# A change to a kernel

A Trainium2 kernel in Tile. Each change is traced through the code before it is run; then its result is given, and at the end why.

## The inputs

From the reference program:

~~~python
D_MODEL = 1024
BATCH = 1
SEQ = 1024
DEPTH = 1
N_META = 16
GRID_W = 64
HEAD_DIM = 64
N_Q_HEADS = 8
N_KV_HEADS = 2
GQA_GROUP = N_Q_HEADS // N_KV_HEADS
ATTN_WIDTH = N_Q_HEADS * HEAD_DIM
KV_WIDTH = N_KV_HEADS * HEAD_DIM
FOURIER_GROUPS = 8
FOURIER_GROUP_DIM = 64
FOURIER_WIDTH = FOURIER_GROUPS * FOURIER_GROUP_DIM
MIX_WIDTH = FOURIER_WIDTH + ATTN_WIDTH
IN_WIDTH = 2 * FOURIER_WIDTH + ATTN_WIDTH + 2 * KV_WIDTH + ATTN_WIDTH
SPLIT_POINTS = (FOURIER_WIDTH, 2 * FOURIER_WIDTH, 2 * FOURIER_WIDTH + ATTN_WIDTH,
                2 * FOURIER_WIDTH + ATTN_WIDTH + KV_WIDTH,
                2 * FOURIER_WIDTH + ATTN_WIDTH + 2 * KV_WIDTH)
Q_BLOCK = 128
ROPE_THETA = 10000.0
AXIS_ROT_DIM = HEAD_DIM // 2
AXIS_N_FREQ = AXIS_ROT_DIM // 2
EPS = 1e-6
PLE_DIM = 256
D_MIX = D_MODEL
RET_HEADS = 4
RET_HEAD_DIM = 128
RET_WIDTH = RET_HEADS * RET_HEAD_DIM
RET_CHUNK = 128
MLA_HEADS = 8
MLA_NOPE_DIM = 64
MLA_ROPE_DIM = 32
MLA_V_DIM = 64
MLA_Q_LORA = 384
def setup_inputs(seed=0):
    out = dict(first_inputs(seed))
    for name, value in second_inputs(seed + 1).items():
        if name != "x":
            out[name + "_2"] = value
    return out
def setup_inputs(seed=0):
    import zlib
    import numpy as np
    out = dict(_drawn_inputs(seed))
    spreads = {}
    factors = {'b_fmix': 3.725,
     'q_norm_g': 8.0,
     'k_norm_g': 8.0,
     'mla_q_norm_2': 7.703,
     'mla_kv_norm_2': 5.123,
     'ple_norm_2': 3.581,
     'b_ple_gate_2': 8.0,
     'ret_gn_w_2': 8.0}
    for name, (base, spread) in spreads.items():
        noise = np.random.default_rng([zlib.crc32(name.encode()), seed]).standard_normal(out[name].shape)
        drawn = base * np.exp(spread * noise) if base else spread * noise
        out[name] = __import__('jax').numpy.asarray(drawn.astype(out[name].dtype))
    for name, factor in factors.items():
        out[name] = (out[name] * factor).astype(out[name].dtype)
    return out
~~~

## The kernel

This version passes the check below. Parts that the changes do not touch are left out, as marked.

~~~python
# ... lines 1 to 3 stand in the diff
import concourse.bass as bass
from concourse import mybir
from concourse.masks import make_identity
F32 = mybir.dt.float32
F32R = mybir.dt.float32r
BF16 = mybir.dt.bfloat16
I32 = mybir.dt.int32
AF = mybir.ActivationFunctionType
ALU = mybir.AluOpType
AX = mybir.AxisListType
PSUM = bass.MemoryType.PSUM
DRAM = bass.MemoryType.DRAM
P = 128
D = 1024
S = 1024
NT = 8
META = 16
L = S + META
EPS = 1e-6
G_CHUNK = [math.exp(P * math.log(1.0 - 2.0 ** (-5.0 - h))) for h in range(4)]
TWO_PI = float(np.nextafter(np.float32(2 * math.pi), np.float32(0)))
def _turn_pieces(n):
    digits = 1591549430918953357688837633725143620344596457404564487476673440588967976342265351
    x = digits * (1 << 200) // 10 ** len(str(digits))
    out, pos = [], 200
    for _ in range(n):
        sh = max(x.bit_length() - 12, 0)
        top = x >> sh
        out.append(float(top) * 2.0 ** (sh - pos))
        x -= top << sh
    return out
TURN = _turn_pieces(6)
def as32(ap):
    return ap.bitcast(F32)
class Ctx:
    def __init__(self, tc, a, out, dbg):
        self.tc, self.nc, self.a, self.out, self.dbg = tc, tc.nc, a, out, dbg
    def setup(self, ctx):
        tc, nc = self.tc, self.nc
        self.cst = ctx.enter_context(tc.tile_pool(name="cst", bufs=1))
        self.dram = ctx.enter_context(tc.tile_pool(name="dram", bufs=1, space=DRAM))
        self.act = ctx.enter_context(tc.tile_pool(name="act", bufs=1, reuse_waits="tile"))
# ... lines 46 to 61 left out
        rows, m = ss.shape
# ... lines 63 to 68 left out
        rows = x.shape[0]
# ... lines 70 to 73 left out
    def transpose_split(self, src, rows, nk, psum, put):
        nc = self.nc
        for k0 in range(0, nk, 4):
            n = min(4, nk - k0)
            pt = psum.tile([P, 4, P], F32, tag="tr", name="pt")
# ... lines 79 to 85 left out
            nc.scalar.copy(out=hi, in_=pt[:, :n, :rows])
            nc.vector.tensor_sub(out=lo, in0=pt[:, :n, :rows], in1=as32(hi))
    def load_split(self, pool, src, k, c, bufs=2, tag="w"):
        nc = self.nc
        st = pool.tile([P, k, c], F32, tag=tag + "s", name="wst", bufs=2)
        nc.sync.dma_start(out=st, in_=src)
        return self.split(pool, st, k, c, bufs, tag)
# ... lines 93 to 103 left out
    def split(self, pool, st, k, c, bufs, tag="w"):
# ... lines 105 to 107 left out
        fs, fh, fl = (t.rearrange("p k c -> p (k c)") for t in (st, wh, wl))
        n = k * c
        for o in range(0, n, 1024):
            e = min(o + 1024, n)
            nc.scalar.copy(out=fh[:, o:e], in_=fs[:, o:e])
        for o in range(0, n, 512):
            e = min(o + 512, n)
            nc.gpsimd.tensor_sub(out=fl[:, o:e], in0=fs[:, o:e], in1=as32(fh[:, o:e]))
        return wh, wl
    def mm3(self, ps, sh, sl, mh, ml, first, last):
# ... lines 118 to 120 left out
        nc.tensor.matmul(ps, sl, mh, start=False, stop=last)
# ... lines 122 to 124 left out
def block_one(cx, xnT_out):
    tc, nc, a, dbg = cx.tc, cx.nc, cx.a, cx.dbg
    w_in = a["w_in"][0]
    with ExitStack() as es:
        UT = [cx.act_pair("ua"), cx.act_pair("ub")]
        right = es.enter_context(tc.tile_pool(name="b1r", bufs=1, side="right", reuse_waits="tile"))
        um = right.tile([P, 2, 8, META], F32R, name="um")
        agate = right.tile([P, 4, S], F32, name="agate")
# ... lines 133 to 137 left out
        with tc.tile_pool(name="p0", bufs=2, side="right", reuse_waits="tile") as xp, \
                tc.tile_pool(name="p0p", bufs=1, space=PSUM) as pp:
            gbc = xp.tile([P, D], F32, name="gbc", bufs=1)
            nc.scalar.dma_start(out=gbc, in_=a["norm_g"][0].partition_broadcast(P))
            for t in list(range(NT)) + [NT]:
                rows = P if t < NT else META
# ... lines 144 to 149 left out
                rs = cx.sumsq_rstd(xt, xn, xp, D)
                nc.vector.scalar_tensor_tensor(
                    out=xn, in0=xt, scalar=rs, in1=gbc[:rows], op0=ALU.mult, op1=ALU.mult
# ... lines 153 to 159 left out
        with tc.tile_pool(name="pe", bufs=1, side="right", reuse_waits="tile") as sp, \
                tc.tile_pool(name="pep", bufs=1, space=PSUM) as pp:
            ple_embed(cx, sp, pp)
            sincos_tables(cx, sp, cx.scd)
        with tc.tile_pool(name="p1w", bufs=1, reuse_waits="tile") as wp, \
                tc.tile_pool(name="p1", bufs=1, side="right", reuse_waits="tile") as sp, \
                tc.tile_pool(name="p1p", bufs=1, space=PSUM) as pp:
# ... lines 167 to 175 left out
            for pr in range(4):
                wh, wl = cx.load_split(wp, w_view(w_in, pr * P, (pr + 1) * P), 8, P)
                fT = sp.tile([P, L], F32, name="fT", bufs=1)
                for half in range(2):
# ... lines 180 to 182 left out
                    nc.scalar.copy(out=fT[:, META + half * 512:META + half * 512 + 512], in_=ps)
                ps = pp.tile([P, 512], F32, tag="mm", name="ps", bufs=3)
                for k in range(8):
                    cx.mm3(ps[:, :META], wh[:, k], wl[:, k], um[:, 0, k], um[:, 1, k], k == 0, k == 7)
                nc.scalar.copy(out=fT[:, :META], in_=ps[:, :META])
# ... lines 188 to 214 left out
                nc.scalar.copy(out=cw.rearrange("p a b -> p (a b)"), in_=ps[:, :256])
                z = sp.tile([87, 12, P], F32, name="z", bufs=1)
                for s in range(4):
                    ps = pp.tile([P, 512], F32, tag="mm", name="ps", bufs=3)
                    for kt in range(3):
                        nc.tensor.matmul(
                            ps[:87, kt * P:(kt + 1) * P],
                            eo[:, s, kt * 87:(kt + 1) * 87],
# ... lines 223 to 226 left out
                    nc.scalar.copy(
# ... lines 228 to 230 left out
                for s in (2, 3, 0, 1):
                    ps = pp.tile([P, 512], F32, tag="dft", name="dps", bufs=4)
                    for kt in range(3):
                        nc.tensor.matmul(
                            ps[:, :261], z[:, 3 * s + kt], tab[:, s, kt], start=(kt == 0), stop=(kt == 2)
# ... lines 236 to 239 left out
                nc.scalar.copy(out=bs[:, 0], in_=be)
                nc.scalar.copy(out=bs[:, 1], in_=bo)
# ... lines 242 to 255 left out
                for half in range(2):
                    hi, lo = mixF[0][half][:, pr], mixF[1][half][:, pr]
                    ys = y[:, half * 512:half * 512 + 512]
                    nc.scalar.copy(out=hi, in_=ys)
                    nc.vector.tensor_sub(out=lo, in0=ys, in1=as32(hi))
            for pr in range(4):
                gh, gl = cx.load_split(wp, w_view(w_in, 1792 + pr * P, 1792 + (pr + 1) * P), 8, P)
                for half in range(2):
# ... lines 264 to 266 left out
                    nc.scalar.activation(
                        out=agate[:, pr, half * 512:half * 512 + 512], in_=ps, func=AF.Silu
                    )
        right = es.enter_context(tc.tile_pool(name="b1q", bufs=1, side="right", reuse_waits="tile"))
        qf = right.tile([P, NT, 512], F32, name="qf")
        v2 = right.tile([P, NT + 1, 2, P], F32R, name="v2")
        ks = [right.tile([P, L], F32R, name=f"ks{j}") for j in range(2)]
        kl = [right.tile([65, L], F32R, name=f"kl{j}") for j in range(2)]
        with tc.tile_pool(name="p1bw", bufs=1, reuse_waits="tile") as wp, \
                tc.tile_pool(name="p1b", bufs=1, side="right", reuse_waits="tile") as sp, \
                tc.tile_pool(name="p1bp", bufs=1, space=PSUM) as pp:
# ... lines 278 to 310 left out
            def chunk(c0):
                W = [cx.load_split(wp, w_view(w_in, c0, c0 + 256, 4 * j, 4 * j + 4), 4, 256, 3)
                     for j in range(2)]
                def run(t):
                    rows = P if t < NT else META
                    ps = pp.tile([P, 256], F32, tag="mm", name="ps", bufs=5)[:rows]
                    for k in range(8):
                        if t < NT:
                            c = (t % 4) * P
                            sh, sl = u_hi(k, t // 4)[:, c:c + P], u_lo(k, t // 4)[:, c:c + P]
                        else:
                            sh, sl = um[:, 0, k], um[:, 1, k]
                        cx.mm3(ps, sh, sl, W[k // 4][0][:, k % 4], W[k // 4][1][:, k % 4], k == 0, k == 7)
# ... lines 324 to 326 left out
            kf = sp.tile([P, NT + 1, P], F32, name="kf")
            for j in range(2):
                nc.gpsimd.memset(as32(kl[j][64:65]), 1.0)
            for t in range(NT + 1):
                rows, ps = run(t)
                rope_norm(
                    ps[:, :P].rearrange("p (h d) -> p h d", h=2), tabs["k"], t, rows, 2,
                    kf[:rows, t].rearrange("p (h d) -> p h d", h=2),
                )
                pv = ps[:, P:].rearrange("p (h d) -> p h d", h=2)
                nc.scalar.copy(out=v2[:rows, t, :, 0:64], in_=pv)
                nc.vector.tensor_sub(
                    out=v2[:rows, t, :, 64:], in0=pv, in1=as32(v2[:rows, t, :, 0:64])
                )
            for t0 in (0, 4, 8):
                n = min(4, NT + 1 - t0)
                w = 512 if t0 < 8 else META
                pt = pp.tile([P, 512], F32, tag="tr", name="ptk", bufs=2)
                for i in range(n):
                    rows = P if t0 + i < NT else META
                    nc.tensor.transpose(
                        pt[:, i * P:i * P + rows], kf[:rows, t0 + i], cx.ident[:rows, :rows]
                    )
                sl = slice(t0 * P, t0 * P + w)
                for j in range(2):
                    r, o = 64 * j, 64 - 64 * j
                    nc.scalar.copy(out=ks[j][r:r + 64, sl], in_=pt[r:r + 64, :w])
                    nc.vector.tensor_copy(out=ks[j][o:o + 64, sl], in_=as32(ks[j][r:r + 64, sl]))
                    nc.vector.tensor_sub(
                        out=kl[j][0:64, sl], in0=pt[r:r + 64, :w], in1=as32(ks[j][r:r + 64, sl])
                    )
            for c in range(2):
                run = chunk(1024 + 256 * c)
                for t in range(NT):
                    rows, ps = run(t)
                    rope_norm(
                        ps.rearrange("p (h d) -> p h d", h=4), tabs["q"], t, rows, 4,
                        qf[:, t, 256 * c:256 * c + 256].rearrange("p (h d) -> p h d", h=4),
                    )
        mixA = cx.act_pair("ma")
        with tc.tile_pool(name="p2", bufs=1, reuse_waits="tile") as sp, \
                tc.tile_pool(name="p2p", bufs=1, space=PSUM) as pp:
            zc = [sp.tile([P, NT, 65], F32, name=f"zc{i}") for i in range(2)]
# ... lines 370 to 379 stand in the diff
                    for i in range(4):
                        nc.tensor.transpose(
                            pt[:64, i * P:(i + 1) * P], qf[:, half * 4 + i, h * 64:(h + 1) * 64], cx.ident
# ... lines 383 to 393 stand in the diff
                    nc.tensor.matmul(
# ... lines 395 to 400 stand in the diff
                        nc.tensor.matmul(
                            mx[:, j], qb[0:64, t * P:(t + 1) * P], ks[kv][0:64, j * 512:j * 512 + 512],
                            start=True, stop=True,
                        )
# ... lines 405 to 410 stand in the diff
                )
                for half in range(2):
                    pc = pp.tile([P, 512], F32, tag="tr", name="pc", bufs=1)
# ... lines 414 to 455 stand in the diff
            tc.tile_pool(name="p3", bufs=1, side="right", reuse_waits="tile") as sp, \
            tc.tile_pool(name="p3p", bufs=1, space=PSUM) as pp:
        W = [cx.load_split(wp, w_view(w_out, 0, D, 2 * j, 2 * j + 2), 2, D, bufs=4) for j in range(4)]
        gf = sp.tile([P, D], F32, name="gf")
        nc.scalar.dma_start(out=gf, in_=a["final_g"].partition_broadcast(P))
        gm = sp.tile([P, D], F32, name="gm")
        nc.scalar.dma_start(out=gm, in_=a["pre_mix_norm_2"][0].partition_broadcast(P))
        for t in range(NT):
            half, c = t // 4, (t % 4) * P
            hx = sp.tile([P, D], F32, name="hx", bufs=3)
            nc.sync.dma_start(out=hx, in_=a["x"][0, t * P:(t + 1) * P])
            for n in range(2):
                ns = slice(n * 512, n * 512 + 512)
                ps = pp.tile([P, 512], F32, tag="mm", name="ps", bufs=4)
                for k in range(8):
                    m = mix[k // 4]
                    cx.mm3(
                        ps, m[0][half][:, k % 4, c:c + P], m[1][half][:, k % 4, c:c + P],
                        W[k // 2][0][:, k % 2, ns], W[k // 2][1][:, k % 2, ns], k == 0, k == 7,
                    )
                nc.vector.tensor_add(out=hx[:, ns], in0=ps, in1=hx[:, ns])
            x1 = sp.tile([P, D], F32, name="x1", bufs=2)
            rs = cx.sumsq_rstd(hx, x1, sp, D)
            nc.vector.scalar_tensor_tensor(out=x1, in0=hx, scalar=rs, in1=gf, op0=ALU.mult, op1=ALU.mult)
            nc.scalar.dma_start(out=cx.x1d[t * P:(t + 1) * P], in_=x1)
            xn = hx
            rs = cx.sumsq_rstd(x1, xn, sp, D)
            nc.vector.scalar_tensor_tensor(out=xn, in0=x1, scalar=rs, in1=gm, op0=ALU.mult, op1=ALU.mult)
            cx.alloc_half(xnT_out, t, "xn")
            def put(k0, n):
                return tuple(xnT_out[k0 // 4][p][half][:, :, c:c + P] for p in range(2))
            cx.transpose_split(xn, P, 8, pp_tr(pp), put)
def sincos_tables(cx, pool, sc):
    nc, a = cx.nc, cx.a
    n = NT * 80
    pi = pool.tile([P, NT], I32, name="posi")
    nc.scalar.dma_start(out=pi, in_=a["positions_2"][0].rearrange("(t p) -> p t", p=P))
    pf = pool.tile([P, NT], F32, name="posf")
    nc.vector.tensor_copy(out=pf, in_=pi)
    inv = pool.tile([P, 80], F32, name="inv")
    nc.scalar.dma_start(out=inv, in_=a["c_inv"].partition_broadcast(P))
    ang = pool.tile([P, NT, 80], F32, name="ang")
    nc.vector.tensor_mul(
        out=ang, in0=pf[:, :, None].to_broadcast([P, NT, 80]),
        in1=inv[:, None, :].to_broadcast([P, NT, 80]),
    )
    ang = ang.rearrange("p t f -> p (t f)")
    ah = pool.tile([P, n], F32R, name="angh")
    nc.vector.tensor_copy(out=ah, in_=ang)
    nc.vector.tensor_sub(out=ang, in0=ang, in1=as32(ah))
    acc = pool.tile([P, n], F32, name="turn")
    ki = pool.tile([P, n], I32, name="ki")
    fr = pool.tile([P, n], F32, name="fr")
    first = True
    for c in TURN:
        for part in (as32(ah), ang):
            nc.vector.tensor_scalar(out=ki, in0=part, scalar1=c, scalar2=None, op0=ALU.mult)
            nc.vector.scalar_tensor_tensor(
                out=acc if first else fr, in0=part, scalar=c, in1=ki, op0=ALU.mult, op1=ALU.subtract
            )
            if not first:
                nc.vector.tensor_add(out=acc, in0=acc, in1=fr)
            first = False
    for i in range(2):
        tb = fr
        nc.vector.tensor_scalar(
            out=tb, in0=acc, scalar1=0.25 if i == 0 else 0.0, scalar2=None, op0=ALU.add
        )
        kr = pool.tile([P, n], F32, name="kr")
        nc.vector.tensor_scalar(out=kr, in0=tb, scalar1=12582912.0, scalar2=None, op0=ALU.add)
        nc.vector.tensor_scalar(out=kr, in0=kr, scalar1=-12582912.0, scalar2=None, op0=ALU.add)
        nc.vector.tensor_sub(out=kr, in0=tb, in1=kr)
        nc.scalar.activation(out=kr, in_=kr, func=AF.Sin, scale=TWO_PI)
        nc.sync.dma_start(out=sc[:, i].rearrange("p t f -> p (t f)"), in_=kr)
def retention(cx, xnT, mixR, sc):
# ... lines 531 to 537 stand in the diff
        nc.gpsimd.tensor_scalar(
            out=cs[:, 2], in0=cs[:, 1], scalar1=-1.0, scalar2=None, op0=ALU.mult
        )
        dm = sp.tile([P, 4, P], F32, name="dm", bufs=1)
        nc.scalar.dma_start(out=dm, in_=a["c_decay"])
        dv = sp.tile([P, 4, 3], F32, name="dv", bufs=1)
        nc.scalar.dma_start(out=dv, in_=a["c_decay_cols"])
        gn = sp.tile([P, 4], F32, name="gn", bufs=1)
        nc.scalar.dma_start(out=gn, in_=a["ret_gn_w_2"][0].rearrange("(h p) -> p h", p=P))
        for h in range(4):
            W = []
            for j in range(2):
                st = wp.tile([P, 4, 4, P], F32, tag="ws", name="wst", bufs=2)
                for q in range(4):
                    nc.sync.dma_start(
                        out=st[:, :, q], in_=w_view(w, 512 * q + P * h, 512 * q + P * h + P, 4 * j, 4 * j + 4)
                    )
                W.append(cx.split(wp, st.rearrange("p k q c -> p k (q c)"), 4, 512, 3))
            R = None
            for t in range(NT):
                half, c = t // 4, (t % 4) * P
                ps = pp.tile([P, 4, P], F32, tag="mm", name="ps", bufs=3)
                pf = ps.rearrange("p q c -> p (q c)")
                for k in range(8):
                    x = xnT[k // 4]
                    cx.mm3(
                        pf, x[0][half][:, k % 4, c:c + P], x[1][half][:, k % 4, c:c + P],
                        W[k // 4][0][:, k % 4], W[k // 4][1][:, k % 4], k == 0, k == 7,
                    )
                sg = sp.tile([P, P], F32, name="sg")
                nc.scalar.activation(out=sg, in_=ps[:, 3], func=AF.Silu)
                v = sp.tile([P, P], F32, name="v")
                nc.scalar.copy(out=v, in_=ps[:, 2])
                x4 = ps[:, 0:2].rearrange("p q (a f) -> p q a f", a=2)
                t1 = sp.tile([P, 2, 2, 64], F32, name="t1")
                t2 = sp.tile([P, 2, 2, 64], F32, name="t2")
                nc.vector.tensor_mul(
# ... lines 575 to 589 left out
                pt = pp.tile([P, 2, P], F32, tag="tr", name="pt", bufs=1)
# ... lines 591 to 593 left out
                nc.scalar.copy(out=qkT, in_=pt)
# ... lines 595 to 602 left out
                if t < NT - 1:
                    nc.tensor.matmul(pu[:, 1], kz, v, start=True, stop=True)
                    Rn = sp.tile([P, P], F32, name="R")
                    if t == 0:
                        nc.scalar.copy(out=Rn, in_=pu[:, 1])
# ... lines 608 to 616 left out
                rs = sp.tile([P, 1], F32, name="rs")
                nc.gpsimd.tensor_scalar(
                    out=rs, in0=mv[:, 1:2], scalar1=dv[:, h, 2:3], scalar2=EPS, op0=ALU.mult, op1=ALU.add
                )
                nc.gpsimd.tensor_tensor(out=rs, in0=rs, in1=cx.mhalf[:, 0:1], op=ALU.pow)
                nc.gpsimd.tensor_mul(out=rs, in0=rs, in1=dv[:, h, 1:2])
                y = sp.tile([P, P], F32, name="y")
                nc.vector.tensor_scalar(
                    out=y, in0=po, scalar1=mv[:, 0:1], scalar2=rs, op0=ALU.subtract, op1=ALU.mult
# ... lines 626 to 630 left out
                nc.scalar.activation(out=hi, in_=py, func=AF.Copy, scale=gn[:, h:h + 1])
                nc.vector.scalar_tensor_tensor(
                    out=lo, in0=py, scalar=gn[:, h:h + 1], in1=as32(hi), op0=ALU.mult, op1=ALU.subtract
# ... lines 634 to 643 left out
def mla_project(cx, xnT, sc, qd, kd, vd):
    tc, nc, a = cx.tc, cx.nc, cx.a
    w = a["w_in_2"][0]
    with tc.tile_pool(name="ct", bufs=1, side="right", reuse_waits="tile") as cp, \
            tc.tile_pool(name="cpp", bufs=1, space=PSUM) as pp:
# ... lines 649 to 651 left out
        with tc.tile_pool(name="lw", bufs=1, reuse_waits="tile") as wp, \
                tc.tile_pool(name="ls", bufs=2, side="right", reuse_waits="tile") as sp:
# ... lines 654 to 662 left out
            for t in range(NT):
# ... lines 664 to 673 left out
                nc.scalar.copy(out=ct.rearrange("p (n c) -> p n c", n=2), in_=ps[:, :, :336])
                cn = sp.tile([P, 640], F32, name="cn")
                for i, (o, n) in enumerate(((0, 384), (384, 256))):
                    rs = cx.sumsq_rstd(ct[:, o:o + n], cn[:, o:o + n], sp, n)
                    nc.vector.scalar_tensor_tensor(
                        out=cn[:, o:o + n], in0=ct[:, o:o + n], scalar=rs, in1=g[:, o:o + n],
# ... lines 680 to 689 left out
            for half in range(2):
                kT = sp.tile([32, 512], F32, name="kT", bufs=1)
                pt = pp.tile([P, 4, P], F32, tag="tr", name="pt", bufs=2)
                for i in range(4):
                    nc.tensor.transpose(pt[:32, i], kr[:, 4 * half + i], cx.ident)
                nc.scalar.copy(out=kT, in_=pt[:32].rearrange("p a b -> p (a b)"))
                nc.sync.dma_start(out=kd[512:544, half * 512:half * 512 + 512], in_=kT)
        with tc.tile_pool(name="uw", bufs=1, reuse_waits="tile") as wp, \
                tc.tile_pool(name="us", bufs=2, side="right", reuse_waits="tile") as sp:
            wk_, wv_ = (a["w_ukv_2"][0].rearrange("(k p) (h j d) -> j p k h d", p=P, j=2, d=64)[j] for j in range(2))
            def load_kv(src):
                st = wp.tile([P, 2, 8, 64], F32, tag="us", name="ust", bufs=2)
                for k in range(2):
                    nc.sync.dma_start(out=st[:, k], in_=src[:, k])
                return cx.split(wp, st.rearrange("p k h d -> p k (h d)"), 2, 512, 2, tag="u")
            wk = load_kv(wk_)
            wv = load_kv(wv_)
            for pr in range(4):
                kt = sp.tile([P, S], F32, name="kt", bufs=1)
                for half in range(2):
                    hs = slice(half * 512, half * 512 + 512)
                    ps = pp.tile([P, 512], F32, tag="mm2", name="pk", bufs=2)
                    for k in range(2):
                        cs_ = slice(pr * P, pr * P + P)
# ... lines 714 to 717 left out
                    nc.scalar.copy(out=kt[:, hs], in_=ps)
                nc.sync.dma_start(out=kd[pr * P:pr * P + P], in_=kt)
            for t in range(NT):
                ts_ = slice(t * P, t * P + P)
                ps = pp.tile([P, 512], F32, tag="mm2", name="pv", bufs=2)
# ... lines 723 to 727 left out
                nc.scalar.copy(out=vt, in_=ps)
                nc.sync.dma_start(out=vd[:, t], in_=vt)
            for g in range(2):
                wq = cx.load_split(wp, w_view(a["w_uq_2"][0], 384 * g, 384 * g + 384), 3, 384, 1, tag="q")
                for th in range(2):
                    qs = sp.tile([P, 4, 384], F32, name="qs", bufs=2)
                    for i in range(4):
                        t = 4 * th + i
                        ts_ = slice(t * P, t * P + P)
# ... lines 737 to 742 left out
                        nc.scalar.copy(out=qs[:, i], in_=ps)
                    qv = qs.rearrange("p t (h d) -> p t h d", h=4)
                    tl = slice(4 * th, 4 * th + 4)
# ... lines 746 to 749 left out
                    nc.sync.dma_start(out=qd[:, tl, 384 * g:384 * g + 384], in_=qs)
def mla_attend(cx, mixM, qd, kd, vd):
    tc, nc, a = cx.tc, cx.nc, cx.a
    scale = 1.0 / math.sqrt(96.0)
    with tc.tile_pool(name="m", bufs=1, reuse_waits="tile") as sp, \
            tc.tile_pool(name="mp", bufs=1, space=PSUM) as pp:
        mk = sp.tile([P, 3, P], BF16, name="mk")
        mf = sp.tile([P, 3, P], F32, name="mf")
        nc.scalar.dma_start(out=mf, in_=a["c_mask"])
        nc.vector.tensor_copy(out=mk, in_=mf)
        idb = sp.tile([P, P], BF16, name="idb")
        nc.vector.tensor_copy(out=idb, in_=cx.ident)
        zc = [sp.tile([P, NT, 97], F32, name=f"zc{i}") for i in range(2)]
        for z in zc:
            nc.gpsimd.memset(z, 0.0)
        qp, ready = {}, {}
        def prep(h):
            if h % 2 == 0:
                qp[h // 2] = sp.tile([P, NT, 192], F32, name="qp", bufs=2)
                nc.sync.dma_start(out=qp[h // 2], in_=qd[:, :, 96 * h:96 * h + 192])
            q = qp[h // 2]
            kf = sp.tile([96, S], F32, name="kf", bufs=2)
            nc.sync.dma_start(out=kf[0:64], in_=kd[64 * h:64 * h + 64])
            nc.sync.dma_start(out=kf[64:96], in_=kd[512:544])
            vf = sp.tile([P, NT, 64], F32, name="vf", bufs=2)
            nc.sync.dma_start(out=vf, in_=vd[:, :, 64 * h:64 * h + 64])
            v2 = sp.tile([P, NT, P], F32R, name="v2", bufs=2)
            nc.scalar.copy(out=v2[:, :, 0:64], in_=vf)
            nc.gpsimd.tensor_sub(out=v2[:, :, 64:], in0=vf, in1=as32(v2[:, :, 0:64]))
            ks = cx.act.tile([P, 4, 512], F32R, tag="act", name="mks", bufs=12)
            ks = ks.rearrange("p (a b) c -> p a (b c)", a=2)
            kh, kl = ks[:, 0], ks[:, 1]
            nc.gpsimd.memset(as32(kh[96:97]), 1.0)
            for half in range(2):
                sl = slice(half * 512, half * 512 + 512)
                nc.scalar.copy(out=kh[:96, sl], in_=kf[:, sl])
                nc.gpsimd.tensor_sub(out=kl[:96, sl], in0=kf[:, sl], in1=as32(kh[:96, sl]))
# ... lines 787 to 792 stand in the diff
                pt = pp.tile([P, 512], F32, tag="tr", name="ptq", bufs=1)
                for i in range(4):
# ... lines 795 to 800 stand in the diff
                mx = pp.tile([P, 1024], F32, tag="mx", name="mx", bufs=1)
                for j in range(0, n, 512):
                    e = min(n, j + 512)
                    diag = e == n
                    nc.tensor.matmul(
                        mx[:, j:e], qh[:96, t * P:(t + 1) * P], kh[:96, j:e], start=True, stop=not diag
# ... lines 807 to 812 stand in the diff
                pc = pp.tile([P, 512], F32, tag="tr", name="pc", bufs=1)
# ... lines 814 to 858 stand in the diff
    for i in range(4):
        nc.tensor.matmul(
            pd[:, i:i + 1], acc[:, i * P:(i + 1) * P], cx.ones[:, 0:1], start=True, stop=True
        )
    r = 64 * (h % 2)
    o = 64 - r
    if h % 2 == 0:
        state[half] = (
            sp.tile([P, 4, 2], F32, tag="rc", name="rc", bufs=4),
            sp.tile([P, 512], F32, tag="ro", name="ro", bufs=3),
        )
    rc, ro = state[half]
    nc.vector.reciprocal(out=rc[:, :, h % 2], in_=pd)
    tmp = sp.tile([P, 512], F32, tag="tmp", name="tmp", bufs=1)
    nc.scalar.copy(out=tmp[r:r + 64], in_=pv[o:o + 64])
    nc.vector.tensor_add(out=ro[r:r + 64], in0=pv[r:r + 64], in1=tmp[r:r + 64])
    if h % 2 == 0:
        return
    rb = pp.tile([P, 512], F32, tag="tr", name="rb", bufs=1)
    rx = sp.tile([P, 4, 2, 64], F32, tag="rx", name="rx", bufs=1)
    nc.gpsimd.tensor_copy(out=rx, in_=rc[:, :, :, None].to_broadcast([P, 4, 2, 64]))
    for i in range(4):
        nc.tensor.matmul(
            rb[:, i * P:(i + 1) * P], rx[:, i].rearrange("p a b -> p (a b)"), cx.ident,
            start=True, stop=True,
        )
    gr = sp.tile([P, 512], F32, tag="gr", name="gr", bufs=1)
    if gate is None:
        nc.vector.tensor_mul(out=gr, in0=rb, in1=ro)
    else:
        nc.vector.tensor_mul(out=gr, in0=rb, in1=gate)
        nc.gpsimd.tensor_mul(out=gr, in0=gr, in1=ro)
    hi, lo = mix[0][half][:, h // 2], mix[1][half][:, h // 2]
    nc.scalar.copy(out=hi, in_=gr)
    nc.vector.tensor_sub(out=lo, in0=gr, in1=as32(hi))
def mixer_out(cx, mix, hnT):
    tc, nc, a = cx.tc, cx.nc, cx.a
    with tc.tile_pool(name="ow", bufs=1, reuse_waits="tile") as wp, \
            tc.tile_pool(name="os", bufs=1, side="right", reuse_waits="tile") as sp, \
            tc.tile_pool(name="op", bufs=1, space=PSUM) as pp:
        W = [cx.load_split(wp, w_view(a["w_o_2"][0], 0, D, 2 * j, 2 * j + 2), 2, D, bufs=4) for j in range(4)]
        gp, gf = cx.bcast(sp, a["post_mix_norm_2"][0], "gp"), cx.bcast(sp, a["pre_ffn_norm_2"][0], "gf")
        for t in range(NT):
# ... lines 902 to 905 left out
            for n in range(2):
                ns = slice(n * 512, n * 512 + 512)
# ... lines 908 to 914 left out
            rs = cx.sumsq_rstd(ps, y, sp, D)
            nc.vector.scalar_tensor_tensor(out=y, in0=ps, scalar=rs, in1=gp, op0=ALU.mult, op1=ALU.mult)
            nc.gpsimd.tensor_add(out=x1, in0=x1, in1=y)
            nc.scalar.dma_start(out=cx.x2d[t * P:(t + 1) * P], in_=x1)
            rs = cx.sumsq_rstd(x1, y, sp, D)
            nc.vector.scalar_tensor_tensor(out=y, in0=x1, scalar=rs, in1=gf, op0=ALU.mult, op1=ALU.mult)
# ... lines 921 to 925 left out
def ffn_and_ple(cx, hnT):
# ... lines 927 to 929 left out
    with tc.tile_pool(name="acc", bufs=1, side="right", reuse_waits="tile") as ap, \
            tc.tile_pool(name="fw", bufs=1, reuse_waits="tile") as wp:
        acc = [ap.tile([P, D], F32, name=f"acc{t}") for t in range(NT)]
        with tc.tile_pool(name="fs", bufs=1, side="right", reuse_waits="tile") as sp, \
                tc.tile_pool(name="fp", bufs=1, space=PSUM) as pp:
            gp = cx.bcast(sp, a["post_ffn_norm_2"][0], "gp")
            f0 = 0
            for gi, gn in enumerate(groups):
# ... lines 938 to 941 left out
                for i in range(gn):
# ... lines 943 to 947 left out
                    for half in range(2):
# ... lines 949 to 962 left out
                        nc.scalar.copy(out=hi, in_=s)
                        nc.vector.tensor_sub(out=lo, in0=s, in1=as32(hi))
                last = gi == len(groups) - 1
# ... lines 966 to 976 left out
                if not last:
                    for c in range(4):
                        wd = down(c)
                        cs = slice(256 * c, 256 * c + 256)
                        for t in range(NT):
                            ps = pp.tile([P, 256], F32, tag="dn", name="dn", bufs=2)
                            product(ps, wd, t)
                            if gi == 0:
                                nc.scalar.copy(out=acc[t][:, cs], in_=ps)
                            else:
                                nc.vector.tensor_add(out=acc[t][:, cs], in0=ps, in1=acc[t][:, cs])
                else:
                    wds = [down(c) for c in range(4)]
                    for t in range(NT):
                        x2 = sp.tile([P, D], F32, name="x2", bufs=2)
                        nc.sync.dma_start(out=x2, in_=cx.x2d[t * P:(t + 1) * P])
                        for c in range(4):
                            cs = slice(256 * c, 256 * c + 256)
                            ps = pp.tile([P, 256], F32, tag="dn", name="dn", bufs=2)
                            product(ps, wds[c], t)
                            nc.vector.tensor_add(out=acc[t][:, cs], in0=ps, in1=acc[t][:, cs])
                        y = sp.tile([P, D], F32, name="y", bufs=1)
                        rs = cx.sumsq_rstd(acc[t], y, sp, D)
                        nc.vector.scalar_tensor_tensor(
                            out=y, in0=acc[t], scalar=rs, in1=gp, op0=ALU.mult, op1=ALU.mult
                        )
                        nc.gpsimd.tensor_add(out=acc[t], in0=x2, in1=y)
                        cx.alloc_half(x3T, t, "x3")
                        half, c = t // 4, (t % 4) * P
                        cx.transpose_split(
                            acc[t], P, 8, pp_tr(pp, 1),
# ... lines 1008 to 1010 left out
        with tc.tile_pool(name="gs", bufs=1, side="right", reuse_waits="tile") as sp, \
                tc.tile_pool(name="gp", bufs=1, space=PSUM) as pp:
            bb = cx.bcast(sp, a["b_ple_gate_2"][0], "bb")
            for c in range(4):
                cs = slice(256 * c, 256 * c + 256)
# ... lines 1016 to 1019 left out
                for t in range(NT):
# ... lines 1021 to 1034 left out
                    nc.vector.tensor_add(out=g, in0=g, in1=acc[t][:, cs])
                    nc.sync.dma_start(out=out[0, t * P:(t + 1) * P, cs], in_=g)
def ple_embed(cx, sp, pp):
# ... lines 1038 to 1040 left out
    for t in range(NT):
# ... lines 1042 to 1046 left out
        for n in range(2):
            ns = slice(n * 512, n * 512 + 512)
# ... lines 1049 to 1051 left out
        rs = cx.sumsq_rstd(ps, e, sp, D)
        nc.vector.scalar_tensor_tensor(out=e, in0=ps, scalar=rs, in1=g, op0=ALU.mult, op1=ALU.mult)
        nc.scalar.dma_start(out=cx.ed[t * P:(t + 1) * P], in_=e)
class pp_tr:
    def __init__(self, pp, bufs=2):
        self.pp, self.bufs = pp, bufs
    def tile(self, shape, dt, tag, name):
        return self.pp.tile(shape, dt, tag=tag, name=name, bufs=self.bufs)
def consts():
# ... lines 1061 to 1075 left out
    for b in range(2):
        sl = slice(64 * b, 64 * b + 64)
        c64[sl, 0, sl] = np.cos(ang) * sc
        c64[sl, 1, sl] = np.sin(ang) * sc
# ... lines 1080 to 1110 left out
def body(tc, a, out, dbg=None):
    with ExitStack() as ctx:
        cx = Ctx(tc, a, out, dbg)
        cx.setup(ctx)
        cx.x1d = cx.dram.tile([S, D], F32, name="x1d")
        cx.x2d = cx.dram.tile([S, D], F32, name="x2d")
        cx.ed = cx.dram.tile([S, D], F32, name="ed")
        cx.scd = cx.dram.tile([P, 2, NT, 80], F32, name="scd")
# ... lines 1119 to 1126 left out
        mixM = cx.act_pair("mm")
        mla_attend(cx, mixM, qd, kd, vd)
        hnT = [[[None, None], [None, None]], [[None, None], [None, None]]]
        mixer_out(cx, [mixR, mixM], hnT)
# ... lines 1131 to 1156 left out
~~~

## The check

Each version is built for the chip and then run in the instruction-level simulator with its race detector on. The run must end, and the outputs must be finite and agree with the reference within bounds. A version can fail by a data race, a semaphore race, a deadlock, NaN or inf, wrong values, a read of memory that it has not written, or a refusal by the build. The simulator fills memory that was never written with NaN and refuses most reads of bytes that still belong to an earlier tile. Tile gives a tile its slot at its first write; tiles of one tag take their slots in the order in which the code first writes them, while other ready work may be reordered; a deadlock over slots is found when the kernel is built. The race detector takes semaphore waits and drains, with what follows from them, as order. Queue order serves between TensorE's matmuls and transposes, except in the row-tile case below; on another engine it does not order a compute instruction's write after an earlier compute instruction's read, whatever the distance. It also counts as data races, when nothing orders them, two engines on one PSUM bank and 32-partition quadrant, reads included; two matmuls from different row tiles of one tiling mode into one bank and quadrant; and two Pool instructions in which different Q7 cores both read or both write the same 16 partitions, the cores being counted from each operand's start partition. A wait on an engine's compute instruction covers its earlier compute instructions. Most reads of SBUF or PSUM bytes last written under another tensor's name are refused, padding included.

## Change 1, to the kernel above

~~~diff
--- before.py
+++ after.py
@@ -1,3 +1,4 @@
+TC_KW = dict(schedule_with_timeline_sim=True)
 import math
 from contextlib import ExitStack
 import numpy as np
@@ -370,10 +371,12 @@
             for z in zc:
                 nc.gpsimd.memset(z, 0.0)
             ready = {}
-            def q_prep(h):
+            def prep(h):
                 qs = cx.act.tile([P, 4, 512], F32R, tag="act", name="qs", bufs=12)
                 qs = qs.rearrange("p (a b) c -> p a (b c)", a=2)
                 qa, qb = ready[h] = (qs[:, 0], qs[0:65, 1])
+                kv = h // 4
+                z = zc[h % 2]
                 for half in range(2):
                     sl = slice(half * 512, half * 512 + 512)
                     pt = pp.tile([P, 512], F32, tag="tr", name="ptq", bufs=1)
@@ -383,11 +386,8 @@
                         )
                     nc.scalar.copy(out=qb[0:64, sl], in_=pt[:64])
                     nc.vector.tensor_sub(out=qa[64:128, sl], in0=pt[:64], in1=as32(qb[0:64, sl]))
-                    nc.vector.tensor_copy(out=qa[0:64, sl], in_=as32(qb[0:64, sl]))
-            def max_prep(h):
-                qa, qb = ready[h]
-                kv = h // 4
-                z = zc[h % 2]
+                    nc.gpsimd.tensor_copy(out=qa[0:64, sl], in_=as32(qb[0:64, sl]))
+                    yield
                 nm = sp.tile([P, 2, NT], F32, tag="nm", name="nm", bufs=2)
                 pm = pp.tile([P, NT, META], F32, tag="tr", name="pm", bufs=1)
                 for t in range(NT):
@@ -395,6 +395,7 @@
                         pm[:, t], qb[0:64, t * P:(t + 1) * P], ks[kv][0:64, S:L], start=True, stop=True
                     )
                 nc.vector.tensor_reduce(out=nm[:, 1], in_=pm, axis=AX.X, op=ALU.max)
+                yield
                 for t in range(NT):
                     mx = pp.tile([P, 2, 512], F32, tag="mx", name="mx", bufs=1)
                     for j in range(2):
@@ -405,6 +406,7 @@
                     nc.vector.tensor_reduce(
                         out=nm[:, 0, t:t + 1], in_=mx, axis=AX.XY, op=ALU.max
                     )
+                    yield
                 nc.vector.tensor_max(out=nm[:, 0], in0=nm[:, 0], in1=nm[:, 1])
                 nc.vector.tensor_scalar(
                     out=z[:, :, 64], in0=nm[:, 0], scalar1=-1.0, scalar2=None, op0=ALU.mult
@@ -414,42 +416,46 @@
                     for i in range(4):
                         nc.tensor.transpose(pc[:65, i * P:(i + 1) * P], z[:, half * 4 + i], cx.ident)
                     nc.scalar.copy(out=qb[64:65, half * 512:half * 512 + 512], in_=pc[64:65])
-            def main(h, half, state):
+                    yield
+            def scores(h, half, kt):
                 qa, qb = ready[h]
                 kv = h // 4
                 sl = slice(half * 512, half * 512 + 512)
-                pv = pp.tile([P, 512], F32, tag="pv", name="pv", bufs=2)
-                acc = sp.tile([P, 512], F32, tag="acc", name="acc", bufs=2)
-                prev = None
-                for kt in range(NT + 1):
-                    rows = P if kt < NT else META
-                    kc = slice(kt * P, kt * P + rows)
-                    s = pp.tile([P, 512], F32, tag="s", name="s", bufs=3)[:rows]
-                    nc.tensor.matmul(s, ks[kv][:, kc], qa[:, sl], start=True, stop=False)
-                    nc.tensor.matmul(s, kl[kv][:, kc], qb[:, sl], start=False, stop=True)
-                    p = sp.tile([P, 512], F32, tag="p", name="p", bufs=4)[:rows]
-                    nc.scalar.activation(out=p, in_=s, func=AF.Exp, scale=0.125)
-                    ph = sp.tile([P, 512], F32R, tag="ph", name="ph", bufs=3)[:rows]
-                    pl = sp.tile([P, 512], F32R, tag="pl", name="pl", bufs=3)[:rows]
-                    nc.scalar.copy(out=ph, in_=p)
-                    nc.vector.tensor_sub(out=pl, in0=p, in1=as32(ph))
-                    nc.tensor.matmul(pv, v2[:rows, kt, kv], ph, start=(kt == 0), stop=False)
-                    nc.tensor.matmul(pv, v2[:rows, kt, kv], pl, start=False, stop=(kt == NT))
-                    if kt == 1:
-                        nc.gpsimd.tensor_add(out=acc, in0=prev, in1=p)
-                    elif kt > 1:
-                        nc.gpsimd.tensor_add(out=acc[:rows], in0=acc[:rows], in1=p)
-                    prev = p
-                attend_tail(cx, sp, pp, h, half, acc, pv, state, mixA, agate[:, h // 2, sl])
-            q_prep(0)
-            max_prep(0)
+                rows = P if kt < NT else META
+                kc = slice(kt * P, kt * P + rows)
+                s = pp.tile([P, 512], F32, tag="s", name="s", bufs=3)[:rows]
+                nc.tensor.matmul(s, ks[kv][:, kc], qa[:, sl], start=True, stop=False)
+                nc.tensor.matmul(s, kl[kv][:, kc], qb[:, sl], start=False, stop=True)
+                p = sp.tile([P, 512], F32, tag="p", name="p", bufs=6)[:rows]
+                nc.scalar.activation(out=p, in_=s, func=AF.Exp, scale=0.125)
+                ph = sp.tile([P, 512], F32R, tag="ph", name="ph", bufs=4)[:rows]
+                pl = sp.tile([P, 512], F32R, tag="pl", name="pl", bufs=4)[:rows]
+                nc.scalar.copy(out=ph, in_=p)
+                nc.vector.tensor_sub(out=pl, in0=p, in1=as32(ph))
+                return p, ph, pl
+            def values(h, half, kt, p, ph, pl, st):
+                kv = h // 4
+                rows = P if kt < NT else META
+                sl = slice(half * 512, half * 512 + 512)
+                if kt == 0:
+                    st["pv"] = pp.tile([P, 512], F32, tag="pv", name="pv", bufs=2)
+                    st["acc"] = sp.tile([P, 512], F32, tag="acc", name="acc", bufs=2)
+                pv, acc = st["pv"], st["acc"]
+                nc.tensor.matmul(pv, v2[:rows, kt, kv], ph, start=(kt == 0), stop=False)
+                nc.tensor.matmul(pv, v2[:rows, kt, kv], pl, start=False, stop=(kt == NT))
+                if kt == 1:
+                    nc.gpsimd.tensor_add(out=acc, in0=st["p"], in1=p)
+                elif kt > 1:
+                    nc.gpsimd.tensor_add(out=acc[:rows], in0=acc[:rows], in1=p)
+                st["p"] = p
+                if kt == NT:
+                    attend_tail(cx, sp, pp, h, half, acc, pv, state, mixA, agate[:, h // 2, sl])
             state = {}
-            for h in range(8):
-                if h + 1 < 8:
-                    q_prep(h + 1)
-                    max_prep(h + 1)
-                for half in range(2):
-                    main(h, half, state)
+            with tc.manual_schedule():
+              weave(
+                [(h, half, kt) for h in range(8) for half in range(2) for kt in range(NT + 1)],
+                prep, scores, values, 18, 2,
+            )
     mix = [mixF, mixA]
     w_out = a["w_out"][0]
     with tc.tile_pool(name="p3w", bufs=1, reuse_waits="tile") as wp, \
@@ -531,7 +537,7 @@
     tc, nc, a = cx.tc, cx.nc, cx.a
     w = a["w_in_2"][0]
     with tc.tile_pool(name="rw", bufs=1, reuse_waits="tile") as wp, \
-            tc.tile_pool(name="rs", bufs=2, side="right", reuse_waits="tile") as sp, \
+            tc.tile_pool(name="rs", bufs=4, side="right", reuse_waits="tile") as sp, \
             tc.tile_pool(name="rp", bufs=1, space=PSUM) as pp:
         cs = sp.tile([P, 3, NT, 64], F32, name="cs", bufs=1)
         nc.scalar.dma_start(out=cs[:, 0:2], in_=sc[:, :, :, 0:64])
@@ -787,6 +793,7 @@
             qs = cx.act.tile([P, 4, 512], F32R, tag="act", name="mqs", bufs=12)
             qs = qs.rearrange("p (a b) c -> p a (b c)", a=2)
             qh, ql = qs[:, 0], qs[:, 1]
+            ready[h] = (qh, ql, kh, kl, v2)
             o = 96 * (h % 2)
             for half in range(2):
                 sl = slice(half * 512, half * 512 + 512)
@@ -795,6 +802,7 @@
                     nc.tensor.transpose(pt[:96, i * P:(i + 1) * P], q[:, half * 4 + i, o:o + 96], cx.ident)
                 nc.scalar.copy(out=qh[:96, sl], in_=pt[:96])
                 nc.vector.tensor_sub(out=ql[:96, sl], in0=pt[:96], in1=as32(qh[:96, sl]))
+                yield
             nm = sp.tile([P, NT], F32, name="nm", bufs=2)
             for t in range(NT):
                 n = (t + 1) * P
@@ -807,6 +815,7 @@
                     )
                 nc.tensor.matmul(mx[:, n - P:n], idb, mk[:, 0], start=False, stop=True)
                 nc.vector.tensor_reduce(out=nm[:, t:t + 1], in_=mx[:, :n], axis=AX.X, op=ALU.max)
+                yield
             z = zc[h % 2]
             nc.vector.tensor_scalar(out=z[:, :, 96], in0=nm, scalar1=-1.0, scalar2=None, op0=ALU.mult)
             for half in range(2):
@@ -814,45 +823,71 @@
                 for i in range(4):
                     nc.tensor.transpose(pc[:97, i * P:(i + 1) * P], z[:, half * 4 + i], cx.ident)
                 nc.scalar.copy(out=qh[96:97, half * 512:half * 512 + 512], in_=pc[96:97])
-            ready[h] = (qh, ql, kh, kl, v2)
-        def main(h, half, state):
+                yield
+        def geometry(half, kt):
+            d = kt - 4 * half
+            return d, min(max(d, 0) * P, 256)
+        def scores(h, half, kt):
             qh, ql, kh, kl, v2 = ready[h]
-            base = half * 512
+            d, off = geometry(half, kt)
+            qc = slice(half * 512 + off, half * 512 + 512)
+            kc = slice(kt * P, kt * P + P)
+            s = pp.tile([P, 512], F32, tag="s", name="s", bufs=3)[:, off:]
+            nc.tensor.matmul(s, kh[:97, kc], qh[:97, qc], start=True, stop=False)
+            nc.tensor.matmul(s, kh[:96, kc], ql[:96, qc], start=False, stop=False)
+            nc.tensor.matmul(s, kl[:96, kc], qh[:96, qc], start=False, stop=(d < 0))
+            if d == 3:
+                nc.tensor.matmul(s, idb, mk[:, 1:3].rearrange("p a b -> p (a b)"), start=False, stop=True)
+            elif d >= 0:
+                nc.tensor.matmul(s[:, :P], idb, mk[:, 2], start=False, stop=True)
+            p = sp.tile([P, 512], F32, name="p", bufs=8)[:, off:]
+            nc.scalar.activation(out=p, in_=s, func=AF.Exp, scale=scale)
+            ph = sp.tile([P, 512], F32R, name="ph", bufs=5)[:, off:]
+            pl = sp.tile([P, 512], F32R, name="pl", bufs=5)[:, off:]
+            nc.scalar.copy(out=ph, in_=p)
+            nc.vector.tensor_sub(out=pl, in0=p, in1=as32(ph))
+            return p, ph, pl
+        def values(h, half, kt, p, ph, pl, st):
+            v2 = ready[h][4]
+            d, off = geometry(half, kt)
             last = 4 * half + 3
-            pv = pp.tile([P, 512], F32, tag="pv", name="pv", bufs=2)
-            acc = sp.tile([P, 512], F32, name="acc", bufs=2)
-            for kt in range(last + 1):
-                d = kt - 4 * half
-                off = min(max(d, 0) * P, 256)
-                n = 512 - off
-                qc = slice(base + off, base + 512)
-                kc = slice(kt * P, kt * P + P)
-                s = pp.tile([P, 512], F32, tag="s", name="s", bufs=3)[:, off:]
-                nc.tensor.matmul(s, kh[:97, kc], qh[:97, qc], start=True, stop=False)
-                nc.tensor.matmul(s, kh[:96, kc], ql[:96, qc], start=False, stop=False)
-                nc.tensor.matmul(s, kl[:96, kc], qh[:96, qc], start=False, stop=(d < 0))
-                if d == 3:
-                    nc.tensor.matmul(s, idb, mk[:, 1:3].rearrange("p a b -> p (a b)"), start=False, stop=True)
-                elif d >= 0:
-                    nc.tensor.matmul(s[:, :P], idb, mk[:, 2], start=False, stop=True)
-                p = (acc if kt == 0 else sp.tile([P, 512], F32, name="p", bufs=4))[:, off:]
-                nc.scalar.activation(out=p, in_=s, func=AF.Exp, scale=scale)
-                ph = sp.tile([P, 512], F32R, name="ph", bufs=3)[:, off:]
-                pl = sp.tile([P, 512], F32R, name="pl", bufs=3)[:, off:]
-                nc.scalar.copy(out=ph, in_=p)
-                nc.vector.tensor_sub(out=pl, in0=p, in1=as32(ph))
-                nc.tensor.matmul(pv[:, off:], v2[:, kt], ph, start=(kt == 0), stop=False)
-                nc.tensor.matmul(pv[:, off:], v2[:, kt], pl, start=False, stop=(kt == last))
-                if kt > 0:
-                    nc.gpsimd.tensor_add(out=acc[:, off:], in0=acc[:, off:], in1=p)
-            attend_tail(cx, sp, pp, h, half, acc, pv, state, mixM, None)
-        prep(0)
+            if kt == 0:
+                st["pv"] = pp.tile([P, 512], F32, tag="pv", name="pv", bufs=2)
+                st["acc"] = sp.tile([P, 512], F32, name="acc", bufs=2)
+            pv, acc = st["pv"], st["acc"]
+            nc.tensor.matmul(pv[:, off:], v2[:, kt], ph, start=(kt == 0), stop=False)
+            nc.tensor.matmul(pv[:, off:], v2[:, kt], pl, start=False, stop=(kt == last))
+            if kt == 1:
+                if off:
+                    nc.gpsimd.tensor_copy(out=acc[:, :off], in_=st["p"][:, :off])
+                nc.gpsimd.tensor_add(out=acc[:, off:], in0=st["p"][:, off:], in1=p)
+            elif kt > 1:
+                nc.gpsimd.tensor_add(out=acc[:, off:], in0=acc[:, off:], in1=p)
+            st["p"] = p
+            if kt == last:
+                attend_tail(cx, sp, pp, h, half, acc, pv, state, mixM, None)
         state = {}
-        for h in range(8):
-            if h + 1 < 8:
-                prep(h + 1)
-            for half in range(2):
-                main(h, half, state)
+        with tc.manual_schedule():
+          weave(
+            [(h, half, kt) for h in range(8) for half in range(2) for kt in range(4 * half + 4)],
+            prep, scores, values, 12, 2,
+        )
+def weave(steps, prep, scores, values, per_head, ahead):
+    for _ in prep(0):
+        pass
+    st, done, gen = {}, {}, iter(())
+    for i in range(len(steps) + ahead):
+        if i < len(steps):
+            if i % per_head == 0:
+                for _ in gen:
+                    pass
+            done[i] = scores(*steps[i])
+        if i >= ahead:
+            values(*steps[i - ahead], *done.pop(i - ahead), st)
+        if i < len(steps):
+            if i % per_head == ahead and steps[i][0] < 7:
+                gen = prep(steps[i][0] + 1)
+            next(gen, None)
 def attend_tail(cx, sp, pp, h, half, acc, pv, state, mix, gate):
     nc = cx.nc
     pd = pp.tile([P, 4], F32, tag="tr", name="pd", bufs=1)
~~~

### Trace

1. The hunks, in order.
 - `TC_KW = dict(schedule_with_timeline_sim=True)`: a module name that no printed line reads.
 - Grouped attention: `q_prep` and `max_prep` merge into a generator `prep`. The copy into `qa[0:64, sl]` moves from VectorE to Pool. Tags `tr`, `mx`, `nm` and `act` are touched.
 - `main` splits into `scores` and `values`; `p` goes 4 to 6, `ph` and `pl` 3 to 4; `pv` and `acc` are kept in a dict `st`.
 - The head loop becomes `weave(..., 18, 2)` under `tc.manual_schedule()`.
 - Retention pool `rs`: bufs 2 to 4.
 - Latent attention: the same split; `p` 4 to 8, `ph`/`pl` 3 to 5; the first `p` is no longer `acc`; weave with 12 and 2.
 - New function `weave`.

2. Loop counts. The grouped step list has 8*2*9 = 144 entries, 18 per head. The latent list has 4 + 8 = 12 per head. Both match `per_head`.
 At i=0, `gen` is empty, `prep(0)` has been exhausted, and `scores(0,0,0)` runs. At i=2, `values(0,0,0)` runs, then `gen = prep(1)` is created and its first segment runs. At i=18, `for _ in gen: pass` drains it before `scores(1,0,0)`.
 At the end, i=144 and 145 run only `values` for steps 142 and 143, so `done` empties. For head 7, `steps[i][0] < 7` is false and `next(gen, None)` meets an exhausted generator.

3. Does every head's preparation finish before its scores? Grouped: 2+1+8+2 = 13 yields, and steps 2 to 17 give 16 calls, so it ends early. Latent: 2+8+2 = 12 yields against 10 calls in steps 2 to 11; the remainder is drained at `i % per_head == 0`, before `done[i] = scores(...)`. `ready[h]` is set in the first segment but is read by `scores` only after the drain. Row 64 of `qb` and row 96 of `qh` are therefore written before they are read.

4. Can `st` mix two halves? `values` runs in strict step order. At `kt == 0` it replaces `pv` and `acc`; the previous half's tail ran at its own `kt == NT` or `kt == last`, one call earlier. `ready[h][4]` at i=12 or 13 belongs to the old head, by its own `h`. No mixing.

5. PSUM banks, grouped: `tr` 1, `mx` 2 (4 KiB), `pv` 2, `s` 3, together 8. Latent: the same 8. Could a generator hold the single `tr` slot across a yield while `attend_tail` wants `pd`? `pt` is last read by `tensor_sub` before the first `yield`; `pm` by `tensor_reduce` before the next; `pc` by `nc.scalar.copy` before the last. `mx` is reduced before its yield. `pd` and `rb` open and close inside the tail. No tile of these tags stays open at a switch, so no circular wait arises there.
 Each accumulation group of several matmuls has its own bank while it is open, so an interleaved start flag does not clear another group's bits. The Trainium skill's page PSUM — Partial Sum Buffer says that a first matmul clears bits only in its own bank and quadrants.

6. SBUF slots in issue order. At `scores(i)`, `p` must be free from step i-6. That tile is last read by `values(i-6)` at loop i-4, or, for a kt=0 tile, by `st["p"]` in `values(i-5)` at loop i-3. Both come earlier. `ph` with 4 slots: step i-4 was consumed at loop i-2. `s` with 3: the Exp of step i-3 is issued already. Latent 8 and 5 have more room. `acc` and `pv` with 2 each: the half before last has had its tail.
 `ro` with 3: two states are open over an even head, and both are consumed by the odd head before the next even tail asks.

7. The `act` tag, 12 slots. Latent: a head takes `mks` and `mqs`. `prep(h+1)` starts at i%12 = 2, after every `scores` of h-1, so two heads hold 4. With mixR and mixM at 4 each, that is exactly 12. Is a slot wanted whose release comes later in the code? mixM is first written at head 1's tails, issued at loops i=17 and i=25. At i=25 head 2 is already in use and head 3 has not started; heads 0 and 1 have no further `scores`. It fits. Grouped attention holds one tile per head, so it has more room. The body of `act_pair` is left out.

8. The Pool copy: `nc.gpsimd.tensor_copy(out=qa[0:64, sl], in_=as32(qb[0:64, sl]))`. Both operands are in SBUF, both start at partition 0, so cores 0 to 3 serve 0 to 63 on both sides. The input bits were rounded by `nc.scalar.copy` into an F32R tile, so the copy adds no error. `split` also has Pool write F32R tiles. The readers in `scores` wait through Tile's dependence on `qa`. PSUM is not touched by Pool.

9. The latent row sums. half=0: kt=0 has off 0; kt=1 has d=1, off=128. `acc[:, :128]` is copied from `st["p"][:, :128]` and `acc[:, 128:]` is the sum of `st["p"][:, 128:]` (384 wide) and `p` (384 wide). kt=2 adds from 256, kt=3 (d=3) from 256. half=1: kt=1 has d=-3, off 0, so no copy. `acc` is complete before the tail's `pd` matmuls. The previous `p` at kt=1 always has off 0, so the indices agree.
 Grouped: kt=1 writes all of `acc`, kt=8 adds 16 rows. Sums unchanged.

10. `zc[h % 2]`: `prep(h+1)` overwrites what `prep(h-1)` used; its `pc` transposes came a head earlier and Tile orders the write after them.

11. SBUF space, grouped attention, in bytes per partition. act 12*8192 = 98304; um 1024; agate 16384; qf 16384; v2 9216; ks and kl 4*4160 = 16640: 157952. p2: zc 4160, nm 128, p 12288, ph 8192, pl 8192, acc 4096, rc 128, ro 6144, tmp, rx and gr 6144: 49472. Total 207424 against about 208 KiB, which leaves about 5,400 for `cst` and anything in the omitted lines. The printed constants `ident`, `ones` and `mhalf` are small; their allocation lines are left out, so this sum is close but not shown to exceed the limit.
 Latent: 98304 + 94976 = 193280, with room.

12. Retention space. act 98304; ws 16384; split 6*8192 = 49152; cs, dm, dv and gn about 8288: 172128. The per-step tiles printed (`sg`, `v`, `t1`, `t2`, `R`, `y`, `rs`) are 4128 bytes, at 4 bufs 16512. The omitted ones have about 24 KB left minus `cst`, that is near 6 KB per set. A rotated q/k pair, `qkT`, `kz` and a score tile would come to about 3 KB. It probably fits; the lines are left out. Apart from the space, more buffers relax the waits for a tag's slots.

13. Correction of scope for step 6: the order was checked as issue order per slot. If `manual_schedule` keeps code order, every wait points backward and no cycle forms. Its definition is not printed; semaphores remain Tile's in any case.

14. Weighing. No changed access reads unwritten or foreign bytes, and no two live tiles share a bank. The riskiest new access is `st["p"]` read at kt=1 after later `p` tiles were allocated; it closes with `bufs=6` and `bufs=8` against at most four live tiles. The residual doubt is the roughly 5,400 bytes in step 11 and the unseen scheduling mode. The forecast is a pass.

Verdict before the run: it passes the check (chance of passing: 77 in 100).

### Result

The version passed the check.

## Why change 1 passed

A near version deadlocked:

~~~text
DeadlockException: Deadlock detected!
Tile kf_10411 (needed by I-10412, InstDMACopy from kernel.py::778) is waiting for a slot of tag 'kf' (without tag= or offset=, a tile's tag is its name) of pool 'm' (bufs=2); all of that tag's slots are held by kf_10132, kf_9855.
Tile v2_9860 (needed by I-9861, InstTensorCopy from kernel.py::783) is waiting for a slot of tag 'v2' (without tag= or offset=, a tile's tag is its name) of pool 'm' (bufs=2); all of that tag's slots are held by v2_9517, v2_9607.
Tile ptq_9891 (needed by I-9892, InstMatmult from kernel.py::802) is waiting for a slot of tag 'tr' of pool 'mp' (bufs=1); all of that tag's slots are held by ptq_9870.
[cut]
~~~

From that version to this one:

~~~diff
--- before.py
+++ after.py
@@ -882,10 +882,11 @@
                 for _ in gen:
                     pass
-                h = steps[i][0] + 1
-                gen = prep(h) if h < 8 else iter(())
             done[i] = scores(*steps[i])
-            next(gen, None)
         if i >= ahead:
             values(*steps[i - ahead], *done.pop(i - ahead), st)
+        if i < len(steps):
+            if i % per_head == ahead and steps[i][0] < 7:
+                gen = prep(steps[i][0] + 1)
+            next(gen, None)
 def attend_tail(cx, sp, pp, h, half, acc, pv, state, mix, gate):
     nc = cx.nc
~~~

The place most easily broken is the latent `v2`, whose tag has `bufs=2`. `values` trails `scores` by `ahead` = 2, so head 0's last value step, 11, runs at loop 13. Only then are its reads of `v2[:, kt]` all issued.

The near version created `prep(h)` at `i % per_head == 0` and called `next(gen, None)` before `values`. At loop 12 the first segment of `prep(2)` then writes a third `v2` while `values` for steps 10 and 11 still stand later in the code. Those reads keep head 0's slot, and head 1 holds the other. The message agrees: `v2_9860` waits at I-9861 with both slots held by `v2_9517` and `v2_9607`, likely heads 2, 0 and 1. The `kf` wait is likely a consequence.

Here `if i % per_head == ahead and steps[i][0] < 7:` stands after `values(...)`. `prep(2)` starts at loop 14, after step 11 at loop 13, so head 0's slot needs nothing issued later. The drain at `i % per_head == 0` still finishes `prep(h + 1)` before its first `scores`.

The deciding rule is slot release after the last reader. It comes from the message and the code; that `tc.manual_schedule()` keeps code order is likely, since its definition is not printed.

On a chip. No chip run of this version is shown, and a pass in the simulator leaves that open.

The trace in hindsight. The forecast was right. The reasons are incomplete: steps 6 and 7 counted `p`, `ph`, `s`, `ro` and `act`, but not the latent `v2`. Step 4 noted that `ready[h][4]` at i=12 or 13 is the old head's, without asking how long that holds one of two slots. Step 7 came nearest, with "`prep(h+1)` starts at i%12 = 2", but tied it to `scores` rather than to the delayed `values`.

Step 13's "every wait points backward" was conditional and, for `v2`, not traced; it holds only through the new place of `gen = prep(...)`. Steps 11 and 12 rested partly on left-out lines, and step 7 on `act_pair`. The pass settles those space and slot doubts for the build and simulator.

To carry over. When consumption is delayed by some steps in software-pipelined code whose order is kept, as likely under `tc.manual_schedule()`, check that the next preparation's first write to each double-buffered tag comes after the delayed last reader of the slot it reuses, not merely after the last score.
